# A change to a kernel

A Trainium2 kernel in Tile for eight cores. Each change is traced through the code before it is run; then its result is given, and at the end why.

## The inputs

From the reference program:

~~~python
D_MODEL = 2048
BATCH = 1
SEQ = 256
DEPTH = 1
CHUNK = 64
EPS = 1e-6
M_WIDTH = D_MODEL // 2
M_HEADS = 4
M_HEAD_DIM = M_WIDTH // M_HEADS
CONV_WIDTH = 4
S_WIDTH = D_MODEL // 4
S_GROUP = 16
S_GROUPS = S_WIDTH // S_GROUP
S_STATE = 64
STEP_MIN = 1e-3
STEP_MAX = 1e-1
N_BRANCH = 2
IN_COLS = 2 * M_WIDTH + S_WIDTH + N_BRANCH * D_MODEL
FFN_HIDDEN = ((-(-8 * D_MODEL // 3) + 255) // 256) * 256
kernel_name = 'hybrid_mlstm_s5_gated_block'
_first_inputs = setup_float32
_narrow_inputs = setup_float32
~~~

The reference program's inputs, by name, type and shape, before any split over the cores:

~~~text
x: bfloat16 [1, 256, 2048]
norm_mix_g: bfloat16 [1, 2048]
w_in: bfloat16 [1, 2048, 6656]
conv_w: bfloat16 [1, 4, 1024]
conv_b: bfloat16 [1, 1024]
w_q: bfloat16 [1, 4, 256, 256]
w_k: bfloat16 [1, 4, 256, 256]
w_v: bfloat16 [1, 4, 256, 256]
w_if: bfloat16 [1, 3072, 8]
b_if: bfloat16 [1, 8]
mh_norm_g: bfloat16 [1, 1024]
skip: bfloat16 [1, 1024]
w_up_m: bfloat16 [1, 1024, 2048]
s5_a_re: bfloat16 [1, 32, 64]
s5_a_im: bfloat16 [1, 32, 64]
s5_log_step: bfloat16 [1, 32]
s5_b_re: bfloat16 [1, 32, 64, 16]
s5_b_im: bfloat16 [1, 32, 64, 16]
s5_c_re: bfloat16 [1, 32, 16, 64]
s5_c_im: bfloat16 [1, 32, 16, 64]
s5_d: bfloat16 [1, 512]
w_glu: bfloat16 [1, 512, 512]
b_glu: bfloat16 [1, 512]
w_up_s: bfloat16 [1, 512, 2048]
b_gate: bfloat16 [1, 4096]
w_out: bfloat16 [1, 2048, 2048]
norm_ffn_g: bfloat16 [1, 2048]
w_ffn_gate: bfloat16 [1, 2048, 5632]
w_ffn_up: bfloat16 [1, 2048, 5632]
w_ffn_down: bfloat16 [1, 5632, 2048]
norm_final_g: bfloat16 [2048]
~~~

## The kernel

This version passes the check below. Parts that the changes do not touch are left out, as marked.

~~~python
import math
import numpy as np
import ml_dtypes
import concourse.bass as bass
from concourse import mybir
from concourse.libnrt import PhysicalAddress, logical_to_physical_core_id
from concourse.replica_groups import get_dma_mask_from_physical
BF = mybir.dt.bfloat16
F32 = mybir.dt.float32
AF = mybir.ActivationFunctionType
OP = mybir.AluOpType
ALL8 = ("core_a", "core_b", "hbm")
HEAD = ("core_a", "core_b")
EPS = 1e-6
MAGIC = 12582912.0
def input_shard_spec():
    return {
        "conv_w": (None, None, HEAD),
        "conv_b": (None, HEAD),
        "w_q": (None, HEAD, None, None),
        "w_k": (None, HEAD, None, None),
        "w_v": (None, HEAD, None, None),
# ... lines 23 to 39 left out
def _consts():
# ... lines 41 to 49 left out
    sel2 = (p[:, None] // 8 == p[None, :] // 8).astype(np.float64)
    cf = np.stack([p, 7 + 8 * q, 8 * q + r], axis=1)
    pc = np.zeros((8, 128, 2))
    for c in range(8):
# ... lines 54 to 57 left out
    f = np.float32
    return cb.astype(ml_dtypes.bfloat16), cf.astype(f), sel2.astype(f), pc.astype(f)
def kernel(tc, ins, outs):
    nc = tc.nc
    out = outs[0]
    V, S, G, T, SP = nc.vector, nc.scalar, nc.gpsimd, nc.tensor, nc.sync
# ... lines 64 to 67 left out
    dpc = nc.inline_tensor(npc, name="pc_tab")
    pid = SP.partition_id()
    par = pid % 2
    hd = pid // 2
    SYNC = mybir.DependencyInfo(mybir.DependencyClass.Sync, mybir.DependencyReason.DATA)
    with (
# ... lines 74 to 79 left out
    ):
        places = {
            "xs": (pra, 0), "wx": (pra, 8), "xT": (pra, 16), "wg0": (pra, 24), "wg1": (pra, 32), "wop": (pra, 40), "wu": (pra, 44),
            "bu": (pra, 0), "y1": (pra, 2), "y2": (pra, 4), "zz": (pra, 6),
            "lf": (pra, 8), "Fc": (pra, 9), "av": (pra, 10), "Mx": (pra, 11), "e2": (pra, 12), "zt": (pra, 13), "om": (pra, 14), "skx": (pra, 15),
# ... lines 85 to 91 left out
        def sb(shape, dt, name):
            if name in places:
                p, o = places[name]
                return p.tile(shape, dt, name=name, tag=name, offset=o * 1024)
            return pool.tile(shape, dt, name=name)
        def tp(shape, dt, tag):
            return tmp.tile(shape, dt, name=tag, tag=tag)
        cnt = [0]
        def ps(shape, dt=F32):
            cnt[0] += 1
            return psp.tile(shape, dt, name="ps%d" % cnt[0], tag="b")
        def ld(out, in_, eng=None, after=None):
            d = (eng or SP).dma_start(out=out, in_=in_)
            if after is not None:
                tc.add_manual_dep(d.ins, after.ins.name, SYNC, reason="order of loads")
            return d
        with tc.manual_schedule():
# ... lines 109 to 117 left out
            rE = sb([128, 8, 256], BF, "rE")
            rO = [sb([128, 8, 256], BF, "rO%d" % j) for j in range(2)]
            xs = sb([128, 2, 2048], BF, "xs")
            xv = ins["x"][0].rearrange("(tt p) d -> p tt d", p=128)
            cb = sb([128, 384], BF, "cb")
            cf = sb([128, 3], F32, "cf")
            pc = sb([128, 2], F32, "pc")
            gmix = sb([128, 16], BF, "gmix")
# ... lines 126 to 133 left out
            W = ins["w_in"][0].rearrange("(p k) c -> p k c", k=16)
            wx = sb([128, 16, 128], BF, "wx")
            wu = sb([128, 16, 64], BF, "wu")
            wop = sb([128, 16, 128], BF, "wop")
            wg = [sb([128, 16, 256], BF, "wg%d" % b) for b in range(2)]
            xT = sb([128, 16, 256], BF, "xT")
            for tt in range(2):
                for i in range(2):
# ... lines 142 to 144 left out
            ld(gmix[:], ins["norm_mix_g"][0].rearrange("(p k) -> p k", k=16), S)
            ld(cf[:], dcf[:], S)
            ld(prA[0:8, :], ins["conv_w"][0].rearrange("j (c p) -> (j c) p", p=128), G)
            ld(prS[0:2, :], ins["s5_a_re"][0].rearrange("(j q) p -> j (q p)", j=2), G)
            ld(prS[2:4, :], ins["s5_a_im"][0].rearrange("(j q) p -> j (q p)", j=2), G)
            ld(prA[8:10, :], ins["conv_b"][0].rearrange("(c p) -> c p", p=128), G)
            lsv = ins["s5_log_step"][0].rearrange("(j q) -> q j", q=2)
            for q in range(2):
                ld(ls[64 * q:64 * q + 64, :], lsv[q:q + 1, :].to_broadcast([64, 2]), G)
            for ri, nm in enumerate(("s5_b_re", "s5_b_im")):
                ld(sB[:, ri, :, :], ins[nm][0].rearrange("(j q) p c -> (q p) j c", j=2), G)
            for ri, nm in enumerate(("s5_c_re", "s5_c_im")):
                ld(sC[:, ri, :], ins[nm][0].rearrange("g c p -> (g c) p"), G)
            for i in range(2):
                ld(wx[:, 8 * i:8 * i + 8, :], W[:, 8 * i:8 * i + 8, bass.ds(pid * 128, 128)])
            ld(wu[:], W[:, :, bass.ds(2048 + pid * 64, 64)])
            ld(cb[:, 128:384], dcb[:, 128:384])
            wq = sb([128, 2, 256], BF, "wq")
            wk = sb([128, 2, 256], BF, "wk")
            wv = sb([128, 2, 256], BF, "wv")
            wif = sb([128, 5, 8], BF, "wif")
            ld(wq[:], ins["w_q"][0, 0].rearrange("(c p) e -> p c e", p=128))
            WIF = ins["w_if"][0]
            ld(wif[:, 0:2, :], WIF[bass.ds(hd * 256, 256), :].rearrange("(c p) g -> p c g", p=128))
            ld(wif[:, 2:4, :], WIF[bass.ds(hd * 256 + 1024, 256), :].rearrange("(c p) g -> p c g", p=128))
            ld(wif[:, 4, :], WIF[bass.ds(pid * 128 + 2048, 128), :])
            ld(bifr[:], ins["b_if"][0].rearrange("(g o) -> g o", o=1))
            ld(wop[:, 0:8, :], W[:, 0:8, bass.ds(1024 + pid * 128, 128)])
            ld(wk[:], ins["w_k"][0, 0].rearrange("(c p) e -> p c e", p=128))
            wvv = ins["w_v"][0, 0].rearrange("(c p) e -> p c e", p=128)
            ld(wv[:, :, 0:128], wvv[:, :, bass.ds(par * 128, 128)])
            ld(wv[:, :, 128:256], wvv[:, :, bass.ds(128 - par * 128, 128)])
            bgv = ins["b_gate"][0].rearrange("(b d) -> b d", b=2)
            for b in range(2):
                ld(prB[2 + 2 * b:4 + 2 * b, :], bgv[b, bass.ds(pid * 256, 256)].rearrange("(c p) -> c p", p=128))
            wglu = sb([128, 4, 512], BF, "wglu")
            wum = sb([128, 8, 256], BF, "wum")
            wus = sb([128, 4, 256], BF, "wus")
            xo = sb([128, 2, 256], BF, "xo")
            ident = cb[:, 0:128]
            maskc = cb[:, 128:384].rearrange("p (s j c) -> p s j c", s=2, j=2)
            negI = sb([128, 128], BF, "negI")
            ones = sb([128, 128], BF, "ones")
            mask = sb([128, 384], BF, "mask")
            wide = sb([128, 256], BF, "wide")
            selres = sb([128, 128], BF, "selres")
            iota = sb([128, 256], F32, "iota")
            sel2 = sb([128, 128], F32, "sel2")
            cc_cm = tc.collective(replica_groups=[list(range(8))],
                                  shared_outs=[t[:] for t in (rG, rS, rM, *rMg, rX, rQ, rR, *rD, rE, *rO)], sems=21)
            with cc_cm as cc:
                sems = iter(cc.sems)
                def exch(dst, src, dst_tile, **kw):
                    sem = next(sems)
                    inc = cc.remote_dma_broadcast_einops(dst, src, remote_sem=sem, **kw)
                    cc.wait_inc(sem, inc, acquire=[dst_tile[:]])
# ... lines 201 to 219 left out
                V.memset(ones[:], 1.0)
                V.tensor_tensor_scan(out=iota[:], data0=onec[:].to_broadcast([128, 256]), data1=onec[:].to_broadcast([128, 256]), initial=-1.0,
                                     op0=OP.mult, op1=OP.add)
                def warm(n):
                    pw_ = ps([128, 512])
                    for _ in range(n):
                        T.matmul(pw_[:, 0:256], lhsT=wz[:, 0:128], rhs=wz[:, 0:256], start=True, stop=True)
# ... lines 227 to 249 left out
                def sumsq(eng, tt, slot, o, n):
                    jk = sb([128, 1024], BF, "jk%d" % jkn[0])
                    jkn[0] += 1
                    xa = xs[:, tt, o:o + n]
                    if eng is S:
                        S.activation(jk[:, 0:n], xa, AF.Square, accum_out=ss[:, tt, slot:slot + 1])
                    else:
                        V.scalar_tensor_tensor(out=jk[:, 0:n], in0=xa, scalar=1.0, in1=xa, op0=OP.mult, op1=OP.mult, accum_out=ss[:, tt, slot:slot + 1])
                def radd(tt):
                    V.tensor_reduce(out=sst[:, tt:tt + 1], in_=ss[:, tt, :], axis=mybir.AxisListType.X, op=OP.add)
                def rnorm(tt):
                    S.activation(r1[:, tt:tt + 1], sst[:, tt:tt + 1], AF.Ln, scale=1.0 / 2048, bias=epst[:])
                    S.activation(r1[:, tt:tt + 1], r1[:, tt:tt + 1], AF.Exp, scale=-0.5)
                def mkdg(tt):
                    V.tensor_scalar(out=dg[:, tt, :], in0=ident, scalar1=r1[:, tt:tt + 1], scalar2=None, op0=OP.mult)
                xsv = xs[:].rearrange("p tt (q k) -> p tt k q", k=16)
                ptb = {}
                def xpose(tt, b):
                    pt = ps([128, 4, 128])
                    for kk in range(4):
                        T.matmul(pt[:, kk, :], lhsT=xsv[:, tt, 4 * b + kk, :], rhs=dg[:, tt, :], start=True, stop=True)
                    ptb[tt, b] = pt
                def evac_dve(tt, b):
                    V.tensor_tensor(out=xT[:, 4 * b:4 * b + 4, tt * 128:tt * 128 + 128], in0=ptb[tt, b][:],
                                    in1=gmf[:, 4 * b:4 * b + 4].unsqueeze(2).to_broadcast([128, 4, 128]), op=OP.mult)
                def evac_act(tt, b):
                    for kk in range(4):
                        k = 4 * b + kk
                        S.activation(xT[:, k, tt * 128:tt * 128 + 128], ptb[tt, b][:, kk, :], AF.Copy, scale=gmf[:, k:k + 1])
                sumsq(S, 0, 0, 0, 1024)
                sumsq(S, 0, 1, 1024, 512)
# ... lines 281 to 289 left out
                for b in range(4):
                    xpose(0, b)
                    if b == 1:
                        pA = ps([128, 14], BF)
                        T.transpose(pA[:, 0:10], prA[:], ident[0:10, 0:10])
                        T.transpose(pA[:, 10:14], prS[:], ident[0:4, 0:4])
                warm(2)
                V.tensor_copy(pcA[:], pA[:])
# ... lines 298 to 306 left out
                evac_dve(0, 3)
                G.tensor_tensor(out=rho[:], in0=are, in1=step[:], op=OP.mult)
                G.tensor_tensor(out=turn[:], in0=aim, in1=step[:], op=OP.mult)
                G.tensor_scalar(out=turn[:], in0=turn[:], scalar1=1.0 / (2 * math.pi), scalar2=None, op0=OP.mult)
                G.tensor_tensor(out=ph[:], in0=iota[:].unsqueeze(1).to_broadcast([128, 2, 256]),
                                in1=turn[:].unsqueeze(2).to_broadcast([128, 2, 256]), op=OP.mult)
                G.tensor_tensor(out=l2[:], in0=are, in1=are, op=OP.mult)
                G.tensor_tensor(out=l3[:], in0=aim, in1=aim, op=OP.mult)
                G.tensor_tensor(out=l2[:], in0=l2[:], in1=l3[:], op=OP.add)
                G.tensor_tensor(out=diag[:], in0=ident.unsqueeze(1).to_broadcast([128, 8, 128]),
                                in1=pcAb[:].unsqueeze(2).to_broadcast([128, 8, 128]), op=OP.mult)
                evac_act(1, 0)
                evac_dve(1, 1)
                S.activation(mag[:], rho[:], AF.Exp)
                evac_act(1, 2)
                evac_dve(1, 3)
                S.preload_act_table_set("silu_and_others")
                warm(4)
                V.tensor_scalar(out=rd[:], in0=ph[:], scalar1=MAGIC, scalar2=MAGIC, op0=OP.add, op1=OP.subtract)
                V.tensor_tensor(out=ph[:], in0=ph[:], in1=rd[:], op=OP.subtract)
                V.reciprocal(l2[:], l2[:])
                V.tensor_scalar(out=mask[:, 0:256], in0=iota[:], scalar1=cf[:, 0:1], scalar2=None, op0=OP.is_ge)
                V.tensor_copy(mask[:, 256:384], mask[:, 0:128])
                V.tensor_scalar(out=negI[:], in0=ident, scalar1=-1.0, scalar2=None, op0=OP.mult)
                V.tensor_scalar(out=wide[:], in0=iota[:], scalar1=cf[:, 1:2], scalar2=None, op0=OP.is_equal)
                V.tensor_scalar(out=selres[:], in0=iota[:, 0:128], scalar1=cf[:, 2:3], scalar2=None, op0=OP.is_equal)
                toks = [slice(0, 128), slice(128, 256)]
                def proj(dst, w, c0, cn, ks=range(16), tok=slice(0, 256)):
                    for k in ks:
                        T.matmul(dst, lhsT=w[:, k, c0:c0 + cn], rhs=xT[:, k, tok], start=(k == 0), stop=(k == 15))
                pxm = ps([128, 256])
                proj(pxm[:], wx, 0, 128)
                xmo = sb([128, 256], BF, "xmo")
                i_xmo = S.activation(xmo[:], pxm[:], AF.Copy)
                exch(rE[:], xmo[:], rE, repeat="R p f -> S p R f")
                ld(wop[:, 8:16, :], W[:, 8:16, bass.ds(1024 + pid * 128, 128)], after=i_xmo)
                ld(prB[0:1, :], ins["mh_norm_g"][:, :])
                ld(prB[1:2, :], ins["skip"][:, :])
                ld(prB[6:8, :], ins["norm_ffn_g"][0].rearrange("(c p) -> c p", p=128))
                ld(prB[8:12, :], ins["b_glu"][0].rearrange("(c p) -> c p", p=128))
                ld(s5d[:], ins["s5_d"][0].rearrange("(p o) -> p o", o=1))
                ld(pc[:], dpc[bass.ds(pid, 1), :, :].rearrange("o p f -> (o p) f"))
                def load_gate(b, k0, k1, after=None):
                    return ld(wg[b][:, k0:k1, :], W[:, k0:k1, bass.ds(2560 + b * 2048 + pid * 256, 256)], after=after)
                load_gate(1, 0, 8)
                load_gate(1, 8, 16)
                pu = ps([64, 256])
                proj(pu[:], wu, 0, 64)
                po = ps([128, 256])
                proj(po[:], wop, 0, 128, range(8))
                uT = sb([64, 256], BF, "uT")
                S.activation(s1[:], ph[:, :, 1], AF.Sin, scale=6.283185)
                S.activation(rd[:], ph[:], AF.Abs)
                S.activation(c1[:], rd[:, :, 1], AF.Sin, scale=-6.283185, bias=hpi[:])
                S.activation(sn[:], ph[:], AF.Sin, scale=6.283185)
                S.activation(cs[:], rd[:], AF.Sin, scale=-6.283185, bias=hpi[:])
                S.activation(uT[:], pu[:], AF.Copy)
                abr = sb([128, 2], F32, "abr")
                abi = sb([128, 2], F32, "abi")
                cfr = sb([128, 2], F32, "cfr")
                cfi = sb([128, 2], F32, "cfi")
                t1 = sb([128, 2], F32, "t1")
                t2 = sb([128, 2], F32, "t2")
                V.tensor_tensor(out=abi[:], in0=mag[:], in1=s1[:], op=OP.mult)
                V.tensor_tensor(out=abr[:], in0=mag[:], in1=c1[:], op=OP.mult)
                V.tensor_scalar(out=abr[:], in0=abr[:], scalar1=-1.0, scalar2=None, op0=OP.add)
                V.tensor_tensor(out=t1[:], in0=abi[:], in1=aim, op=OP.mult)
                V.tensor_tensor(out=cfi[:], in0=abi[:], in1=are, op=OP.mult)
                V.tensor_tensor(out=cfr[:], in0=abr[:], in1=are, op=OP.mult)
                V.tensor_tensor(out=t2[:], in0=abr[:], in1=aim, op=OP.mult)
                V.tensor_tensor(out=cfr[:], in0=cfr[:], in1=t1[:], op=OP.add)
                V.tensor_tensor(out=cfi[:], in0=cfi[:], in1=t2[:], op=OP.subtract)
                V.tensor_tensor(out=cfr[:], in0=cfr[:], in1=l2[:], op=OP.mult)
                V.tensor_tensor(out=cfi[:], in0=cfi[:], in1=l2[:], op=OP.mult)
                cfrb = cfr[:].unsqueeze(2).to_broadcast([128, 2, 16])
                cfib = cfi[:].unsqueeze(2).to_broadcast([128, 2, 16])
                bb = sb([128, 2, 2, 16], F32, "bb")
                u1 = sb([128, 2, 2, 16], F32, "u1")
                for ri in range(2):
                    V.tensor_tensor(out=bb[:, :, ri, :], in0=sB[:, ri, :, :], in1=cfrb, op=OP.mult)
                    V.tensor_tensor(out=u1[:, :, ri, :], in0=sB[:, 1 - ri, :, :], in1=cfib, op=OP.mult)
                V.tensor_copy(xm[:, :, 4:260], rE[:, bass.ds(pair, 2), :])
                V.tensor_tensor(out=bb[:, :, 0, :], in0=bb[:, :, 0, :], in1=u1[:, :, 0, :], op=OP.subtract)
                V.tensor_tensor(out=bb[:, :, 1, :], in0=bb[:, :, 1, :], in1=u1[:, :, 1, :], op=OP.add)
                Z = sb([128, 2, 2, 64], BF, "Z")
                sC2 = sb([64, 2, 2, 64], BF, "sC2")
                G.tensor_copy(sC2[:], sC[:].unsqueeze(2).to_broadcast([64, 2, 2, 64]))
                G.tensor_copy(xo[:], xs[:, :, bass.ds(pidG * 256, 256)])
                pcg = sb([64, 256], BF, "pcg")
                for i in range(2):
                    G.tensor_copy(pcg[:, 128 * i:128 * i + 128], pc[0:64, i:i + 1].to_broadcast([64, 128]))
                for j in range(2):
                    V.tensor_tensor(out=Z[:, j, :, :].rearrange("p r (g c) -> p r g c", c=16),
                                    in0=bb[:, j, :, :].unsqueeze(2).to_broadcast([128, 2, 4, 16]),
                                    in1=maskc[:, 0, j, :].rearrange("p (g c) -> p g c", c=16).unsqueeze(1).to_broadcast([128, 2, 4, 16]),
                                    op=OP.mult)
                xmt = xm[:, :, 4:260]
                xc = sb([128, 2, 256], BF, "xc")
                for c in range(2):
                    pv = ps([128, 256])
                    for jj in range(4):
                        T.matmul(pv[:], lhsT=diag[:, 2 * jj + c, :], rhs=xm[:, c, 1 + jj:257 + jj], start=(jj == 0), stop=(jj == 3))
                    S.activation(xc[:, c, :], pv[:], AF.Silu, bias=pcA[:, 8 + c:9 + c])
                BT = sb([64, 2, 2, 128], BF, "BT")
                pz = ps([64, 2, 2, 128], BF)
                for j in range(2):
                    for ri in range(2):
                        T.transpose(pz[:, j, ri, :], Z[:, j, ri, :], ident)
                V.tensor_copy(BT[:], pz[:])
                CT = sb([128, 3, 2, 64], BF, "CT")
                pct = ps([128, 2, 64], BF)
                for ri in range(2):
                    T.transpose(pct[:, ri, :], sC2[:, ri, :, :].rearrange("p a b -> p (a b)"), ident[0:64, 0:64])
                V.tensor_tensor(out=CT[:, 0:2, :, :], in0=pct[:, 0, :].unsqueeze(1).unsqueeze(1).to_broadcast([128, 2, 2, 64]), in1=maskc, op=OP.mult)
                V.tensor_tensor(out=CT[:, 2, :, :], in0=pct[:, 1, :].unsqueeze(1).to_broadcast([128, 2, 64]), in1=maskc[:, 1, :, :], op=OP.mult)
# ... lines 422 to 429 left out
                pk = [ps([128, 256]) for _ in range(2)]
                for w, dsts in ((wq, (pq[:, 0, :], pq[:, 1, :])), (wk, (pk[0][:], pk[1][:]))):
                    for e in range(2):
                        for c in range(2):
                            T.matmul(dsts[e], lhsT=w[:, c, e * 128:e * 128 + 128], rhs=xc[:, c, :], start=(c == 0), stop=(c == 1))
                V.tensor_copy(qT[:], pq[:])
                for e in range(2):
                    S.activation(kT[:, e, :], pk[e][:], AF.Copy, scale=0.0625)
                vT = sb([128, 256], BF, "vT")
                pvt = ps([128, 256])
                for c in range(2):
                    T.matmul(pvt[:], lhsT=wv[:, c, 0:128], rhs=xmt[:, c, :], start=(c == 0), stop=(c == 1))
                S.activation(vT[:], pvt[:], AF.Copy)
                bu = sb([128, 2, 2, 256], BF, "bu")
                pbs = [None, None]
                def drive(j):
                    pbs[j] = ps([128, 2, 256])
                    for ri in range(2):
                        T.matmul(pbs[j][:, ri, :], lhsT=BT[:, j, ri, :], rhs=uT[:], start=True, stop=True)
                    S.activation(bu[:, j, :, :], pbs[j][:], AF.Copy)
                drive(0)
                pg = ps([8, 256])
# ... lines 452 to 455 left out
                S.activation(gp[:, 0, :], pg[:], AF.Identity, bias=bif8[:])
                drive(1)
                zz = sb([128, 2, 2, 256], BF, "zz")
                y1 = sb([128, 2, 2, 256], BF, "y1")
                y2 = sb([128, 2, 2, 256], BF, "y2")
                csb = [cs[:, j, :].unsqueeze(1).to_broadcast([128, 2, 256]) for j in range(2)]
                snb = [sn[:, j, :].unsqueeze(1).to_broadcast([128, 2, 256]) for j in range(2)]
                V.tensor_tensor(out=y1[:, 0, :, :], in0=bu[:, 0, :, :], in1=csb[0], op=OP.mult)
                i_gp = V.scalar_tensor_tensor(out=gp[:, 1, :], in0=pg[:], scalar=bif8[:], in1=gp[:, 0, :], op0=OP.add, op1=OP.subtract)
                exch(rG[:].rearrange_multi_partition("(r g) i t -> r g i t", g=8), gp[:], rG, repeat="R g i t -> S R g i t")
                V.tensor_tensor(out=y2[:, 0, :, :], in0=bu[:, 0, :, :], in1=snb[0], op=OP.mult)
                load_gate(0, 0, 8, after=i_gp)
                load_gate(0, 8, 16)
                ld(wus[:], ins["w_up_s"][0].rearrange("(r p) c -> p r c", p=128))
                ld(wglu[:], ins["w_glu"][0].rearrange("(r p) c -> p r c", p=128))
                ld(wum[:], ins["w_up_m"][0].rearrange("(r p) c -> p r c", p=128))
                wout = sb([128, 8, 2, 256], BF, "wout")
                WO = ins["w_out"][0].rearrange("(r j p) c -> p r j c", j=2, p=128)
                ld(wout[:, :, 0, :], WO[:, :, 0, :])
                pB = ps([128, 12], BF)
                T.transpose(pB[:], prB[:], ident[0:12, 0:12])
                G.memset(rO[1][:], 0.0)
                pcB = sb([128, 12], F32, "pcB")
                pcH = sb([128, 12], F32, "pcH")
                S.activation(pcB[:], pB[:], AF.Copy)
                G.tensor_scalar(out=pcH[:], in0=pcB[:], scalar1=0.5, scalar2=None, op0=OP.mult)
                s5f = sb([64, 1], F32, "s5f")
                G.tensor_copy(s5f[:], s5d[:])
                proj(po[:], wop, 0, 128, range(8, 14))
                to = sb([128, 256], F32, "to")
                V.tensor_tensor(out=y1[:, 1, :, :], in0=bu[:, 1, :, :], in1=csb[1], op=OP.mult)
                V.tensor_tensor(out=y2[:, 1, :, :], in0=bu[:, 1, :, :], in1=snb[1], op=OP.mult)
                pzr = [None, None]
                def zrot(j):
                    pr_ = ps([128, 2, 256])
                    T.matmul(pr_[:, 0, :], lhsT=ident, rhs=y1[:, j, 0, :], start=True, stop=False)
                    T.matmul(pr_[:, 0, :], lhsT=ident, rhs=y2[:, j, 1, :], start=False, stop=True)
                    T.matmul(pr_[:, 1, :], lhsT=ident, rhs=y1[:, j, 1, :], start=True, stop=False)
                    T.matmul(pr_[:, 1, :], lhsT=negI[:], rhs=y2[:, j, 0, :], start=False, stop=True)
                    pzr[j] = pr_
                zrot(0)
                pif = [None, None]
                def gsum(i):
                    pif[i] = ps([128, 256])
                    for part in range(2):
                        T.matmul(pif[i][:], lhsT=pcg[:, 128 * i:128 * i + 128], rhs=rG[:, part, :], start=(part == 0), stop=(part == 1))
                gsum(1)
                lf = sb([128, 256], F32, "lf")
                S.activation(lf[:], pif[1][:], AF.Abs)
                S.activation(lf[:], lf[:], AF.Exp, scale=-1.0)
                S.activation(lf[:], lf[:], AF.Ln, bias=1.0)
                z1 = sb([128, 2, 256], F32, "z1")
                G.tensor_tensor(out=z1[:, 0, :], in0=y1[:, 1, 0, :], in1=y2[:, 1, 1, :], op=OP.add)
                G.tensor_tensor(out=z1[:, 1, :], in0=y1[:, 1, 1, :], in1=y2[:, 1, 0, :], op=OP.subtract)
                pzr[1] = z1
                proj(po[:], wop, 0, 128, range(14, 16))
                gsum(0)
                skx = sb([128, 256], F32, "skx")
                qa = sb([128, 256], F32, "qa")
                pg1 = [ps([128, 256]), None]
                proj(pg1[0][:], wg[1], 0, 128, range(4))
                proj(pg1[0][:], wg[1], 0, 128, range(4, 8))
                psc = ps([128, 384])
                for e in range(2):
                    T.matmul(psc[:, 0:256], lhsT=kT[:, e, 0:128], rhs=qT[:, e, :], start=(e == 0), stop=(e == 1))
                for e in range(2):
                    T.matmul(psc[:, 256:384], lhsT=kT[:, e, 128:256], rhs=qT[:, e, 128:256], start=(e == 0), stop=(e == 1))
                vs = sb([128, 2, 256], BF, "vs")
                pvs = ps([128, 2, 256])
                for t in range(2):
                    for c in range(2):
                        T.matmul(pvs[:, t, :], lhsT=xmt[:, c, t * 128:t * 128 + 128], rhs=wv[:, c, :], start=(c == 0), stop=(c == 1))
                def scan(j, ri):
                    mb = mag[:, j:j + 1].to_broadcast([128, 256])
                    V.tensor_tensor_scan(out=zz[:, j, ri, :], data0=mb, data1=pzr[j][:, ri, :], initial=0.0, op0=OP.mult, op1=OP.add)
                scan(0, 0)
                scan(0, 1)
# ... lines 533 to 537 left out
                V.scalar_tensor_tensor(out=lf[:], in0=pif[1][:], scalar=0.0, in1=lf[:], op0=OP.min, op1=OP.subtract)
                S.activation(to[:], po[:], AF.Relu, bias=forty[:])
                S.activation(to[:], to[:], AF.Exp, scale=-1.0, bias=forty[:])
                S.activation(to[:], to[:], AF.Ln, bias=1.0)
                S.activation(vs[:], pvs[:], AF.Copy)
                S.activation(to[:], to[:], AF.Exp, scale=-1.0)
                scan(1, 1)
                proj(pg1[0][:], wg[1], 0, 128, range(8, 16))
                pg0 = [ps([128, 256]), None]
                proj(pg0[0][:], wg[0], 0, 128, range(7))
                scm = sb([128, 384], F32, "scm")
                Fc = sb([128, 256], F32, "Fc")
# ... lines 550 to 553 left out
                for t in range(2):
                    jk2 = tp([128, 128], F32, "jk2")
                    V.scalar_tensor_tensor(out=jk2[:], in0=av[:, t * 128:t * 128 + 128], scalar=1.0, in1=ident, op0=OP.mult, op1=OP.mult,
                                           accum_out=ac[:, t:t + 1])
                Mx = sb([128, 256], F32, "Mx")
# ... lines 559 to 567 left out
                T.matmul(py[:], lhsT=CT[:, 2, 1, :], rhs=y2[:, 1, 0, :], start=False, stop=True)
                V.tensor_tensor(out=scm[:], in0=psc[:], in1=mask[:], op=OP.mult)
                dd0 = sb([128, 384], F32, "dd0")
                S.activation(dd0[:, 0:256], Mx[:], AF.Exp, scale=-1.0, bias=ac[:, 0:1])
# ... lines 572 to 575 left out
                def gate(b, c):
                    S.activation(gt[b][:, c, :], (pg0, pg1)[b][c][:], AF.Tanh, scale=0.5, bias=pcH[:, 2 + 2 * b + c:3 + 2 * b + c])
# ... lines 578 to 580 left out
                sc = sb([128, 384], BF, "sc")
                G.tensor_scalar(out=skx[:], in0=xc[:, bass.ds(parG, 1), :].rearrange("p o t -> p (o t)"), scalar1=pcB[:, 1:2], scalar2=None, op0=OP.mult)
                G.tensor_tensor(out=skx[:], in0=to[:], in1=skx[:], op=OP.mult)
                S.activation(e2[:], e2[:], AF.Exp, scale=-2.0, bias=lne[:])
                V.scalar_tensor_tensor(out=sc[:], in0=dd0[:], scalar=1.0, in1=scm[:], op0=OP.min, op1=OP.mult)
                V.scalar_tensor_tensor(out=ys[:], in0=uT[:], scalar=s5f[:], in1=py[:], op0=OP.mult, op1=OP.add)
                S.activation(yw[:], ys[:], AF.Square, scale=math.sqrt(0.044715))
                V.scalar_tensor_tensor(out=yw[:], in0=yw[:], scalar=1.0, in1=ys[:], op0=OP.add, op1=OP.mult)
                V.tensor_scalar(out=yw[:], in0=yw[:], scalar1=-26.0, scalar2=None, op0=OP.max)
                proj(pg0[0][:], wg[0], 0, 128, range(7, 12))
                pn = [ps([128, 256]) for _ in range(2)]
                pd = ps([128, 256])
# ... lines 593 to 600 left out
                S.activation(yw[:], yw[:], AF.Exp, scale=-1.5957691216)
                proj(pg0[0][:], wg[0], 0, 128, range(12, 16))
                pss = ps([128, 256])
                for e in (1, 0):
                    T.matmul(pss[:], lhsT=ones[:], rhs=sq[:, e, :], start=(e == 1), stop=(e == 0))
                pg1[1] = ps([128, 256])
                proj(pg1[1][:], wg[1], 128, 128, range(2))
                V.scalar_tensor_tensor(out=zt[:], in0=e2[:], scalar=1e17, in1=zt[:], op0=OP.min, op1=OP.max)
                V.scalar_tensor_tensor(out=zt[:], in0=pss[:], scalar=1.0 / 256, in1=zt[:], op0=OP.mult, op1=OP.add)
# ... lines 610 to 623 left out
                gate(0, 0)
                proj(pg1[1][:], wg[1], 128, 128, range(2, 16))
                gate(1, 1)
                yr = sb([128, 4, 256], BF, "yr")
# ... lines 628 to 631 left out
                for c in range(2):
                    for tt in range(2):
                        T.transpose(pxo[:, c, tt * 128:tt * 128 + 128], xo[:, tt, c * 128:c * 128 + 128], ident)
                xoT = sb([128, 2, 256], BF, "xoT")
                xog = sb([128, 2, 256], F32, "xog")
# ... lines 637 to 639 left out
                pgh = [ps([128, 128]) for _ in range(2)]
                proj(pgh[0][:], wg[0], 128, 128, range(16), toks[0])
                proj(pgh[1][:], wg[0], 128, 128, range(4), toks[1])
                WG = ins["w_ffn_gate"][0].rearrange("(r j p) c -> p r j c", j=2, p=128)
                WU = ins["w_ffn_up"][0].rearrange("(r j p) c -> p r j c", j=2, p=128)
                wf = [None, None]
                def load_f(j, i, g, after=None):
                    if wf[j] is None:
                        wf[j] = sb([128, 8, 1408], BF, "wf%d" % j)
                    ld(wf[j][:, 2 * i:2 * i + 2, 704 * g:704 * g + 704], (WU if g else WG)[:, 2 * i:2 * i + 2, j, :], after=after)
                ld(wout[:, :, 1, :], WO[:, :, 1, :], after=i_om)
                load_f(0, 0, 0)
                load_f(0, 0, 1)
# ... lines 653 to 660 left out
                for t, tok in enumerate(toks):
                    if t == 1:
                        proj(pgh[1][:], wg[0], 128, 128, range(4, 16), tok)
                    S.activation(gt[0][:, 1, tok], pgh[t][:], AF.Tanh, scale=0.5, bias=pcH[:, 3:4])
                    mg = sb([128, 2, 128], BF, "mg%d" % t)
# ... lines 666 to 679 left out
                    exch(rMg[t][:], mg[:], rMg[t], repeat="R p c f -> S p R c f")
                load_f(0, 1, 0, after=i_mg)
                warm(8)
                x1 = sb([128, 2, 256], BF, "x1")
# ... lines 684 to 704 left out
                def ffn_mm(i, j, rs=range(8), t=None):
                    tok = slice(0, 256) if t is None else toks[t]
                    for gu, o in ((None, 640),) if i == 5 else ((0, i * 128), (1, 768 + i * 128)):
                        dst = pf[5][:, tok] if i == 5 else pf[i][:, gu, tok]
                        for r in rs:
                            rhs = rX[:, :, r, j, :] if t is None else rX[:, t, r, j, :]
                            T.matmul(dst, lhsT=wf[j][:, r, o:o + 128], rhs=rhs, start=(j == 0 and r == 0 and gu != 1 and t == 0),
                                     stop=(j == 1 and r == 7 and gu != 0))
                load_f(0, 1, 1, after=i_xgs[0])
                load_f(0, 2, 0, after=i_x1)
                load_f(0, 2, 1)
                load_f(0, 3, 0)
# ... lines 717 to 726 left out
                for c in range(2):
                    for tt in range(2):
                        T.transpose(pxr[:, tt, c * 128:c * 128 + 128], x1[:, c, tt * 128:tt * 128 + 128], ident)
                pq2 = ps([128, 256])
                for c in range(2):
# ... lines 732 to 738 left out
                exch(rR[:].rearrange_multi_partition("(r q) tt f -> r q tt f", q=16), xr[:], rR,
                     rearrange="R (S q) tt f -> S R q tt f")
                load_f(1, 1, 1, after=i_xr)
                for i in (2, 3):
                    load_f(1, i, 0)
                    load_f(1, i, 1)
                WD = ins["w_ffn_down"][0]
                wfd = []
                for i in range(5):
                    wfd.append(sb([128, 2048], BF, "wfd%d" % i))
                    ld(wfd[i][:], WD[bass.ds(pid * 704 + i * 128, 128), :])
                wfd5 = sb([128, 4, 256], BF, "wfd5")
                wfd6 = sb([64, 512], BF, "wfd6")
                for o, pp in ((0, pid), (64, hd * 2 + (1 - par))):
                    ld(wfd5[o:o + 64, :, :], WD[bass.ds(pp * 704 + 640, 64), :].rearrange("p (f b) -> p f b", f=4)[:, :, bass.ds(par * 256, 256)])
                ld(wfd6[:], WD[bass.ds(pid * 704 + 640, 64), 1536:2048])
                ld(sel2[:], ds2[:])
                gf = sb([128, 256], BF, "gf")
# ... lines 757 to 774 left out
                for i in (5, 0, 1, 2, 3, 4):
# ... lines 776 to 792 left out
                    if i < 5:
                        V.tensor_tensor(out=hT[:, i, :], in0=ga[:, i, :], in1=ub[:, i, :], op=OP.mult)
                V.tensor_copy(hT[64:128, 5, :], rS[:, bass.ds(mate, 1), :].rearrange("p o f -> p (o f)"))
                S.preload_act_table_set("natural_log_exp_and_others")
                ov = out[0].rearrange("(tt r q) (e f) -> tt q e r f", tt=2, r=8, e=8)
# ... lines 798 to 800 left out
                def down_mm(part, k, js=(0, 1, 2, 3, 5, 4)):
# ... lines 802 to 809 left out
                    for h, pdn in enumerate(pds[part, k]):
                        for i in js:
# ... lines 812 to 816 left out
                            else:
                                T.matmul(pdn[:, bass.ds(parT * 256, 256)], lhsT=hT[:, 5, tok], rhs=wfd5[:, fc, :], start=False, stop=False)
                def down_out(part, k):
                    db, pd_ = dbs[part], pds[part, k]
                    if part == 4:
                        S.activation(db[:, k, cols[0]], pd_[0][:], AF.Copy)
                        r = V.tensor_copy(db[:, k, cols[1]], pd_[1][:])
                    elif k == 0:
                        r = V.tensor_copy(db[:, k, :], pd_[0][:])
                    else:
                        r = S.activation(db[:, k, :], pd_[0][:], AF.Copy)
                    if k == len(dparts[part][1]) - 1:
                        exch(rD[part][:].rearrange_multi_partition("(r q) k f -> r q k f", q=16), db[:], rD[part],
                             rearrange="R (S q) k f -> S R q k f")
                    return r
                def gather(tt, fcs):
                    if tt not in pz2:
                        pz2[tt] = ps([128, 256])
                        T.matmul(pz2[tt][:], lhsT=selres[:], rhs=rR[:, tt, :], start=True, stop=False)
                    for part, (t, fs) in enumerate(dparts):
                        for k, fc in enumerate(fs):
                            if t == tt and fc in fcs:
                                for h in range(2):
                                    e = 2 * fc + h
                                    T.matmul(pz2[tt][:], lhsT=wide[:, 7 - e:135 - e], rhs=rD[part][:, k, cols[h]], start=False, stop=(e == 7))
                def stats(tt):
                    s3[tt] = sb([128, 1], F32, "s3%d" % tt)
                    jkf = sb([128, 256], F32, "jkf%d" % tt)
                    zg[tt] = sb([128, 256], F32, "zg%d" % tt)
                    S.activation(jkf[:], pz2[tt][:], AF.Square, accum_out=s3[tt][:])
                    V.tensor_tensor(out=zg[tt][:], in0=pz2[tt][:], in1=gf[:], op=OP.mult)
                def scale(tt):
                    ps3 = ps([128, 1])
                    T.matmul(ps3[:], lhsT=sel2[:], rhs=s3[tt][:], start=True, stop=True)
                    r3[tt] = sb([128, 1], F32, "r3%d" % tt)
                    S.activation(r3[tt][:], ps3[:], AF.Ln, scale=1.0 / 2048, bias=epst[:])
                    S.activation(r3[tt][:], r3[tt][:], AF.Exp, scale=-0.5)
                ob = [sb([128, 256], BF, "ob%d" % j) for j in range(2)]
                def emit(tt):
                    V.tensor_scalar(out=ob[tt][:], in0=zg[tt][:], scalar1=r3[tt][:], scalar2=None, op0=OP.mult)
                def store(eng, tt, j):
                    return eng.dma_start(out=ov[tt].rearrange("q e r f -> (q e) r f")[64 * j:64 * j + 64], in_=rO[tt][64 * j:64 * j + 64, :, :])
                for part in range(2):
                    for k in range(2):
# ... lines 861 to 875 left out
                emit(0)
                exch(rO[0][:], ob[0][:], rO[0], repeat="R p f -> S p R f")
                down_out(3, 0)
                down_mm(4, 0)
                i_db = down_out(4, 0)
                for j in range(2):
                    st = store(SP, 0, j)
                    tc.add_manual_dep(st.ins, i_db.ins.name, SYNC, reason="order of stores")
# ... lines 884 to 889 left out
                for arm in tc.SwitchCoreId([mybir.EngineType.Pool], n=512):
# ... lines 891 to 893 left out
                    for j in range(4):
                        cc.remote_dma(rO[1][quarters[j], arm.logical % 8, :], ob[1][quarters[j], :], remote_sem=rsem[j], pid=pa.pnc, routing_id=pa.rid,
                                      dma_engine_mask=get_dma_mask_from_physical(arm.pa.phys, to_phys))
                    if arm.logical == first:
                        total = sum(get_dma_mask_from_physical(logical_to_physical_core_id(first + r, arm.node_id_4), to_phys).bit_count() for r in range(8))
                        for j in range(4):
                            cc.wait_inc(rsem[j], total, acquire=[rO[1][quarters[j], :, :]])
                for j in range(4):
                    dst = ov[1].rearrange("q e r f -> (q e) r f")[quarters[j]]
                    (SP if j % 2 == 0 else S).dma_start(out=dst, in_=rO[1][quarters[j], :, :])
~~~

## The check

Each version is built for the chip and then run in the instruction-level simulator with its race detector on. The run must end, and the outputs must be finite and agree with the reference within bounds. A version can fail by a data race, a semaphore race, a deadlock, NaN or inf, wrong values, a read of memory that it has not written, or a refusal by the build. The simulator fills memory that was never written with NaN and refuses most reads of bytes that still belong to an earlier tile. Tile gives a tile its slot at its first write; tiles of one tag take their slots in the order in which the code first writes them, while other ready work may be reordered; a deadlock over slots is found when the kernel is built.

## Change 1, to the kernel above

~~~diff
--- before.py
+++ after.py
@@ -163,17 +163,12 @@
             wk = sb([128, 2, 256], BF, "wk")
             wv = sb([128, 2, 256], BF, "wv")
             wif = sb([128, 5, 8], BF, "wif")
-            ld(wq[:], ins["w_q"][0, 0].rearrange("(c p) e -> p c e", p=128))
             WIF = ins["w_if"][0]
             ld(wif[:, 0:2, :], WIF[bass.ds(hd * 256, 256), :].rearrange("(c p) g -> p c g", p=128))
             ld(wif[:, 2:4, :], WIF[bass.ds(hd * 256 + 1024, 256), :].rearrange("(c p) g -> p c g", p=128))
             ld(wif[:, 4, :], WIF[bass.ds(pid * 128 + 2048, 128), :])
             ld(bifr[:], ins["b_if"][0].rearrange("(g o) -> g o", o=1))
-            ld(wop[:, 0:8, :], W[:, 0:8, bass.ds(1024 + pid * 128, 128)])
-            ld(wk[:], ins["w_k"][0, 0].rearrange("(c p) e -> p c e", p=128))
-            wvv = ins["w_v"][0, 0].rearrange("(c p) e -> p c e", p=128)
-            ld(wv[:, :, 0:128], wvv[:, :, bass.ds(par * 128, 128)])
-            ld(wv[:, :, 128:256], wvv[:, :, bass.ds(128 - par * 128, 128)])
+            ld(wop[:, 0:12, :], W[:, 0:12, bass.ds(1024 + pid * 128, 128)])
             bgv = ins["b_gate"][0].rearrange("(b d) -> b d", b=2)
             for b in range(2):
                 ld(prB[2 + 2 * b:4 + 2 * b, :], bgv[b, bass.ds(pid * 256, 256)].rearrange("(c p) -> c p", p=128))
@@ -325,11 +320,6 @@
                 V.tensor_scalar(out=rd[:], in0=ph[:], scalar1=MAGIC, scalar2=MAGIC, op0=OP.add, op1=OP.subtract)
                 V.tensor_tensor(out=ph[:], in0=ph[:], in1=rd[:], op=OP.subtract)
                 V.reciprocal(l2[:], l2[:])
-                V.tensor_scalar(out=mask[:, 0:256], in0=iota[:], scalar1=cf[:, 0:1], scalar2=None, op0=OP.is_ge)
-                V.tensor_copy(mask[:, 256:384], mask[:, 0:128])
-                V.tensor_scalar(out=negI[:], in0=ident, scalar1=-1.0, scalar2=None, op0=OP.mult)
-                V.tensor_scalar(out=wide[:], in0=iota[:], scalar1=cf[:, 1:2], scalar2=None, op0=OP.is_equal)
-                V.tensor_scalar(out=selres[:], in0=iota[:, 0:128], scalar1=cf[:, 2:3], scalar2=None, op0=OP.is_equal)
                 toks = [slice(0, 128), slice(128, 256)]
                 def proj(dst, w, c0, cn, ks=range(16), tok=slice(0, 256)):
                     for k in ks:
@@ -337,9 +327,14 @@
                 pxm = ps([128, 256])
                 proj(pxm[:], wx, 0, 128)
                 xmo = sb([128, 256], BF, "xmo")
-                i_xmo = S.activation(xmo[:], pxm[:], AF.Copy)
+                i_xmo = V.tensor_copy(xmo[:], pxm[:])
                 exch(rE[:], xmo[:], rE, repeat="R p f -> S p R f")
-                ld(wop[:, 8:16, :], W[:, 8:16, bass.ds(1024 + pid * 128, 128)], after=i_xmo)
+                ld(wq[:], ins["w_q"][0, 0].rearrange("(c p) e -> p c e", p=128), after=i_xmo)
+                ld(wk[:], ins["w_k"][0, 0].rearrange("(c p) e -> p c e", p=128))
+                wvv = ins["w_v"][0, 0].rearrange("(c p) e -> p c e", p=128)
+                ld(wv[:, :, 0:128], wvv[:, :, bass.ds(par * 128, 128)])
+                ld(wv[:, :, 128:256], wvv[:, :, bass.ds(128 - par * 128, 128)])
+                ld(wop[:, 12:16, :], W[:, 12:16, bass.ds(1024 + pid * 128, 128)])
                 ld(prB[0:1, :], ins["mh_norm_g"][:, :])
                 ld(prB[1:2, :], ins["skip"][:, :])
                 ld(prB[6:8, :], ins["norm_ffn_g"][0].rearrange("(c p) -> c p", p=128))
@@ -350,17 +345,29 @@
                     return ld(wg[b][:, k0:k1, :], W[:, k0:k1, bass.ds(2560 + b * 2048 + pid * 256, 256)], after=after)
                 load_gate(1, 0, 8)
                 load_gate(1, 8, 16)
-                pu = ps([64, 256])
-                proj(pu[:], wu, 0, 64)
+                V.tensor_scalar(out=mask[:, 0:256], in0=iota[:], scalar1=cf[:, 0:1], scalar2=None, op0=OP.is_ge)
+                V.tensor_copy(mask[:, 256:384], mask[:, 0:128])
+                V.tensor_scalar(out=negI[:], in0=ident, scalar1=-1.0, scalar2=None, op0=OP.mult)
+                V.tensor_scalar(out=wide[:], in0=iota[:], scalar1=cf[:, 1:2], scalar2=None, op0=OP.is_equal)
+                V.tensor_scalar(out=selres[:], in0=iota[:, 0:128], scalar1=cf[:, 2:3], scalar2=None, op0=OP.is_equal)
+                pu = ps([128, 2, 64])
+                for tt in range(2):
+                    for k in range(16):
+                        T.matmul(pu[:, tt, :], lhsT=xT[:, k, tt * 128:tt * 128 + 128], rhs=wu[:, k, :], start=(k == 0), stop=(k == 15))
                 po = ps([128, 256])
-                proj(po[:], wop, 0, 128, range(8))
+                proj(po[:], wop, 0, 128, range(12))
+                us = sb([128, 2, 64], BF, "us")
+                puT = ps([64, 256], BF)
                 uT = sb([64, 256], BF, "uT")
                 S.activation(s1[:], ph[:, :, 1], AF.Sin, scale=6.283185)
                 S.activation(rd[:], ph[:], AF.Abs)
                 S.activation(c1[:], rd[:, :, 1], AF.Sin, scale=-6.283185, bias=hpi[:])
+                S.activation(us[:], pu[:], AF.Copy)
+                for tt in range(2):
+                    T.transpose(puT[:, tt * 128:tt * 128 + 128], us[:, tt, :], ident)
                 S.activation(sn[:], ph[:], AF.Sin, scale=6.283185)
                 S.activation(cs[:], rd[:], AF.Sin, scale=-6.283185, bias=hpi[:])
-                S.activation(uT[:], pu[:], AF.Copy)
+                S.activation(uT[:], puT[:], AF.Copy)
                 abr = sb([128, 2], F32, "abr")
                 abi = sb([128, 2], F32, "abi")
                 cfr = sb([128, 2], F32, "cfr")
@@ -395,6 +402,7 @@
                 pcg = sb([64, 256], BF, "pcg")
                 for i in range(2):
                     G.tensor_copy(pcg[:, 128 * i:128 * i + 128], pc[0:64, i:i + 1].to_broadcast([64, 128]))
+                G.memset(rO[1][:], 0.0)
                 for j in range(2):
                     V.tensor_tensor(out=Z[:, j, :, :].rearrange("p r (g c) -> p r g c", c=16),
                                     in0=bb[:, j, :, :].unsqueeze(2).to_broadcast([128, 2, 4, 16]),
@@ -474,14 +482,13 @@
                 ld(wout[:, :, 0, :], WO[:, :, 0, :])
                 pB = ps([128, 12], BF)
                 T.transpose(pB[:], prB[:], ident[0:12, 0:12])
-                G.memset(rO[1][:], 0.0)
                 pcB = sb([128, 12], F32, "pcB")
                 pcH = sb([128, 12], F32, "pcH")
                 S.activation(pcB[:], pB[:], AF.Copy)
                 G.tensor_scalar(out=pcH[:], in0=pcB[:], scalar1=0.5, scalar2=None, op0=OP.mult)
                 s5f = sb([64, 1], F32, "s5f")
                 G.tensor_copy(s5f[:], s5d[:])
-                proj(po[:], wop, 0, 128, range(8, 14))
+                proj(po[:], wop, 0, 128, range(12, 16))
                 to = sb([128, 256], F32, "to")
                 V.tensor_tensor(out=y1[:, 1, :, :], in0=bu[:, 1, :, :], in1=csb[1], op=OP.mult)
                 V.tensor_tensor(out=y2[:, 1, :, :], in0=bu[:, 1, :, :], in1=snb[1], op=OP.mult)
@@ -508,7 +515,6 @@
                 G.tensor_tensor(out=z1[:, 0, :], in0=y1[:, 1, 0, :], in1=y2[:, 1, 1, :], op=OP.add)
                 G.tensor_tensor(out=z1[:, 1, :], in0=y1[:, 1, 1, :], in1=y2[:, 1, 0, :], op=OP.subtract)
                 pzr[1] = z1
-                proj(po[:], wop, 0, 128, range(14, 16))
                 gsum(0)
                 skx = sb([128, 256], F32, "skx")
                 qa = sb([128, 256], F32, "qa")
~~~

### Trace

1. The hunks in order.
 (a) Early SP loads: the loads of `wq`, `wk` and both halves of `wv` leave; the first `wop` load grows from rows 0:8 to 0:12.
 (b) Five V instructions that write `mask`, `negI`, `wide`, `selres` leave their place before `toks`.
 (c) `i_xmo` becomes `V.tensor_copy`; the `wq`, `wk`, `wv` loads come after it, the first with `after=i_xmo`; the last `wop` load becomes 12:16 with no `after`.
 (d) The five V instructions return after the gate loads. `pu` becomes [128, 2, 64], tokens on partitions; `po` starts with `range(12)`; new SBUF tile `us` [128, 2, 64] BF and new PSUM tile `puT` [64, 256] BF, tag "b".
 (e) `us` is copied from `pu`, two transposes fill `puT`, and `uT` is read from `puT`.
 (f) `G.memset(rO[1][:], 0.0)` moves up behind the `pcg` copies.
 (g) `po` goes on with `range(12, 16)`; the `range(14, 16)` call leaves.

2. Are the moved weights loaded before they are read? The first printed readers are the `wq`/`wk` matmuls in `for w, dsts in ((wq, ...), (wk, ...))`, then `wv[:, c, 0:128]` for `pvt`. Both stand after the new loads in program order, so Tile makes the matmuls wait on those DMAs. `wvv` is defined immediately before its two loads. Columns 0:128 and 128:256 are both written, as before. Left-out lines 201 to 219, 227 to 249, 281 to 289 and 298 to 306 lie between the old and new positions and cannot be inspected; no printed line there reads these tiles.

3. Can `after=i_xmo` block the SP queue for ever? SP then waits for `V.tensor_copy(xmo[:], pxm[:])`. That needs `pxm`, hence `wx` and `xT`, hence `xs`, `gmf` and `r1`. The loads of `xs`, `gmix`, `cf`, `wx` all precede the blocked load in program order. V in front of `i_xmo` has the `xT` evacuations, `rd`, `ph`, `l2`; these need G results built from `prA`, `prS` and `ls`, loaded on G. None needs `wq`, `wk`, `wv`, `wop` 12:16, `pc` or the late `prB` rows. No cycle. The former `after=i_xmo` already placed an equal wait on SP before the `prB`, `s5d` and `pc` loads, only with S as producer. `i_gp` shows that a V instruction works as such a source, being used for `load_gate(0, 0, 8, after=i_gp)`.

4. Is the new `i_xmo` legal? VectorE reads fp32 PSUM and writes bf16 SBUF, one PSUM input. `exch(rE[:], xmo[:], ...)` reads `xmo` after it by data dependence. The semaphore taken by `next(sems)` is unchanged in order, and no exchange is added, so `sems=21` still fits.

5. The five moved V instructions: is any result read in the gap? Their printed readers are `negI` in `zrot`, `mask` in `scm`, `wide` in `gather`, `selres` in `gather`. All come far later. Inputs `iota`, `cf` and `ident` have early writers. `rd` and `ph` are finished before and are not touched by the block. On V the block now stands between `i_xmo` and `abi`, with no waits of its own beyond those inputs, so these instructions only change when V is busy.

6. `wop` and `po` counts. Loads cover 0:12 and 12:16, 16 rows, with the same column offset 1024 + pid*128. Matmuls: `range(12)` gives k = 0 with start, k = 1, ..., 6, ..., 11 neither flag; `range(12, 16)` gives k = 12, 13, 14 and 15 with stop. Exactly 16 once each; the former split 8 + 6 + 2 is also 16. The bank of `po` stays open in between, and every other start goes to another "b" tile. The Trainium skill states that a first matmul clears the bits only of the bank it writes, so the partial sum stays. `S.activation(to[:], po[:], AF.Relu, ...)` comes after k = 15.

7. `pu` shapes. lhsT is `xT[:, k, tt*128 : tt*128+128]`, K = 128, M = 128; rhs `wu[:, k, :]`, N = 64; out [128, 64]. tt = 0, k = 0 starts; k = 15 stops; tt = 1, k = 0 starts again in the same bank. Does that second start damage group 0? It clears only bits, and group 0 has ended: no later matmul adds to `pu[:, 0, :]`. Its data stays readable. 2*64*4 = 512 bytes, within a bank. Value: `pu[t, tt, c]` is the sum over k of x times w, the transpose of the old `pu[c, tt*128+t]`.

8. The transposes. `us[:, tt, :]` is [128, 64] BF; `ident` is [128, 128] BF; output `puT[:, tt*128 : tt*128+128]` is [64, 128] BF. Dtypes match. Could the paired 2-byte writes land wrong? The runs have 128 elements and start at bytes 0 and 256, unit step, so each pair is an aligned word. The second transpose clears bits of the bank, not data, and nothing accumulates there. `S.activation(uT[:], puT[:], AF.Copy)` reads bf16 from PSUM, legal. One rounding to bf16 happens in `us`; the transpose is exact, so `uT` carries that same single rounding. Readers `rhs=uT[:]` in `drive` and `in0=uT[:]` in `ys` still see [64, 256] in token order.

9. Does the S/PE order now close a loop? S: `s1`, `rd`, `c1`, `us`, `sn`, `cs`, `uT`. PE: `pu`, `po` 0..11, transposes, then the conv matmuls. `us` waits for `pu`, which is ahead of everything waiting on these S instructions. The transposes wait for `us`; S in front of `us` needs only `ph` and `hpi`. `uT` waits for the transposes. The `po` matmuls in between wait on `wop` 0:12, loaded in the early SP group ahead of any `after`. All arrows follow program order. `AF.Copy` between `Sin` calls costs no table question, since copy sits in every set.

10. PSUM slots. One more "b" tile is taken between `po` and the first `pv`. If slots rotated strictly over 8, the passing code would already have stuck: `po`, two `pv`, `pz`, `pct`, `pq`, two `pk` make 8, and `pvt` would need `po`, whose last matmul came later. So slots come from whatever is free. At `puT` the printed live tiles are `po`, `pu` and `puT`, with `ptb`, `pA` and `pxm` read by earlier lines. `puT` is released by `uT`, which precedes the `pv` allocations. Later peaks do not contain it.

11. `rO[1]` memset. It writes on G, SBUF, a legal operand. Does an earlier or remote access to `rO[1]` fall between the old and new positions? The intervening printed code exchanges only `rG`. Peers write `rO[1]` at the end through `cc.remote_dma(rO[1]...)`, after several exchanges. G.memset still precedes `pcH` on G, and `pcH` feeds `gate`, hence `mg` and its exchange; the chain by which peers learn of this core's progress contains the memset as before, only earlier. `pcg` ahead of it waits for `pc`, loaded by SP without any dependence on G's later work.

12. Space: `us` adds 256 bytes per partition. Its entry in the left-out `places` lines, if any, cannot be seen, and no total can be formed.

13. Weighing. No printed step yields a fault. The riskiest new access is the read of `puT` for `uT`, closed by the two `T.transpose(puT[:, tt * 128:tt * 128 + 128], us[:, tt, :], ident)` lines, which fill all 256 columns on 64 partitions. What stays open is unseen: tight SBUF for `us`, or a hidden early reader. The forecast is a pass.

Verdict before the run: it passes the check (chance of passing: 87 in 100).

### Result

The version passed the check.

## Why change 1 passed

A near version produced NaN or inf:

~~~text
concourse.bass_interp.WorkerFailure: Worker process crashed during simulation: 1 (exit code 1), 2 (exit code 1), 3 (exit code 1), 4 (exit code 1), 5 (exit code 1), 6 (exit code 1), 7 (exit code 1), 8 (exit code 1)
Worker 1 raised bass_rust.NonfiniteError: ps16_458 has 16384 nan elements, 100%
(The other workers' errors are in this exception's `raised`, and on stderr.)
~~~

From that version to this one:

~~~diff
--- before.py
+++ after.py
@@ -359,6 +359,4 @@
                 us = sb([128, 2, 64], BF, "us")
                 puT = ps([64, 256], BF)
-                for tt in range(2):
-                    T.transpose(puT[:, tt * 128:tt * 128 + 128], us[:, tt, :], ident)
                 uT = sb([64, 256], BF, "uT")
                 S.activation(s1[:], ph[:, :, 1], AF.Sin, scale=6.283185)
@@ -366,4 +364,6 @@
                 S.activation(c1[:], rd[:, :, 1], AF.Sin, scale=-6.283185, bias=hpi[:])
                 S.activation(us[:], pu[:], AF.Copy)
+                for tt in range(2):
+                    T.transpose(puT[:, tt * 128:tt * 128 + 128], us[:, tt, :], ident)
                 S.activation(sn[:], ph[:], AF.Sin, scale=6.283185)
                 S.activation(cs[:], rd[:], AF.Sin, scale=-6.283185, bias=hpi[:])
~~~

The easiest place to break is the new tile `us`: PE reads it in `T.transpose(puT[:, tt * 128:tt * 128 + 128], us[:, tt, :], ident)`, and its only printed writer is `S.activation(us[:], pu[:], AF.Copy)`. The code decides the case: that writer stands above both transposes, so each transpose depends on the copy and waits for it. Both halves of `us` are then filled from `pu`, the transposes cover columns 0:128 and 128:256 of `puT`, and `uT` reads only written data.

The near version differs in one thing: the two transposes stand directly after the `ps` call, above the activation that writes `us`. A read traced ahead of its only write has no producer to wait for; the write merely becomes a later access of the same tile. The transposes therefore take never-written bytes, which the simulator fills with NaN.

The message fits. It names a PSUM tile with 16384 NaN elements, 100%, and `puT` is [64, 256], which is 16384 elements. It gives no source line, and `pu`, at 128 by 128, has as many elements; but the moved lines write only `puT`, so the tile is likely `puT`. All eight workers crashed, as expected of code that every core runs alike. Moving the transposes below the activation is the whole difference, and the passing version has it.

On a chip. No chip run of this version is shown, and a pass in the simulator leaves that open.

The trace in hindsight. The forecast was right. Step 9 decided it: "The transposes wait for `us`", with the S order listing `us` before `sn`. It states the order without naming the failure that the reverse order gives, and step 13 instead singles out the read of `puT`, which is one access further on. The pass settles, for the simulator, the doubts of step 13: `us` fits in SBUF and no hidden line reads a moved tile too early. Step 2 could not inspect the left-out lines, step 12 could not see `places`, and step 10 inferred slot behaviour with `pq` declared in left-out lines; its count of 8 includes that unseen tile.

To carry over. When a change routes a value through a new staging tile, check that the line writing the tile stands in the code above every line reading it; the dependence tracking orders a read only after writes already traced.
